# A change to a kernel

A Trainium2 kernel in Tile for eight cores. Each change is traced through the code before it is run; then its result is given, and at the end why.

## The inputs

From the reference program:

~~~python
D_MODEL = 1024
BATCH = 1
SEQ = 256
DEPTH = 2
HEAD_DIM = 64
N_HEADS = D_MODEL // HEAD_DIM
N_HEADS_A = N_HEADS // 2
N_HEADS_B = N_HEADS - N_HEADS_A
WIDTH_A = N_HEADS_A * HEAD_DIM
WIDTH_B = N_HEADS_B * HEAD_DIM
CHUNK = 128
Q_BLOCK = 128
CONV_WIDTH = 3
CONV_DIM = D_MODEL
D_FF = ((8 * D_MODEL // 3 + 127) // 128) * 128
MACARON_WEIGHT = 0.5
N_SUB = 3
N_EVEN = (DEPTH + 1) // 2
N_ODD = DEPTH // 2
EPS = 1e-6
kernel_name = "hybrid_gmlp_stickbreak_shortconv_macaron_adaln"
_drawn_inputs = setup_float32
def setup_float32(seed: int = 0) -> dict:
    key = jax.random.key(0)
    ks = jax.random.split(key, 18)
    f32 = jnp.float32
    D = D_MODEL
    def nrm(k, shape, fan_in):
        return jax.random.normal(k, shape, f32) * (fan_in ** -0.5)
    return {
        "x": jax.random.normal(ks[0], (BATCH, SEQ, D), f32),
        "c": jax.random.normal(ks[1], (BATCH, D), f32),
        "mod_w": nrm(ks[2], (DEPTH, D, 3 * N_SUB * D), D) * 0.5,
        "mod_b": 0.02 * jax.random.normal(ks[3], (DEPTH, 3 * N_SUB * D), f32),
        "norm_g": 1.0 + 0.02 * jax.random.normal(ks[4], (DEPTH, N_SUB, D), f32),
        "ffn_w_gate": nrm(ks[5], (DEPTH, 2, D, D_FF), D),
        "ffn_w_up": nrm(ks[6], (DEPTH, 2, D, D_FF), D),
        "ffn_w_down": nrm(ks[7], (DEPTH, 2, D_FF, D), D_FF),
        "hy_w_in": nrm(ks[8], (N_EVEN, D, 2 * WIDTH_A + 3 * WIDTH_B), D),
        "hy_w_out": nrm(ks[9], (N_EVEN, WIDTH_A + WIDTH_B, D), WIDTH_A + WIDTH_B),
        "gm_vnorm_g": 1.0 + 0.02 * jax.random.normal(ks[10], (N_EVEN, WIDTH_A), f32),
        "gm_w_s": nrm(ks[11], (N_EVEN, N_HEADS_A, CHUNK, CHUNK), CHUNK),
        "gm_b_s": 1.0 + 0.02 * jax.random.normal(ks[12], (N_EVEN, N_HEADS_A, CHUNK), f32),
        "sc_w_in": nrm(ks[13], (N_ODD, D, 3 * CONV_DIM), D),
        "sc_conv_w": nrm(ks[14], (N_ODD, CONV_WIDTH, CONV_DIM), CONV_WIDTH),
        "sc_w_out": nrm(ks[15], (N_ODD, CONV_DIM, D), CONV_DIM),
        "final_norm_g": 1.0 + 0.02 * jax.random.normal(ks[16], (D,), f32),
    }
def setup_float32(seed=0):
    import zlib
    import numpy as np
    out = dict(_drawn_inputs(seed))
    spreads = {}
    factors = {'norm_g': 3.909, 'gm_vnorm_g': 8.0, 'gm_b_s': 8.0, 'final_norm_g': 2.86}
    for name, (base, spread) in spreads.items():
        noise = np.random.default_rng([zlib.crc32(name.encode()), seed]).standard_normal(out[name].shape)
        drawn = base * np.exp(spread * noise) if base else spread * noise
        out[name] = __import__('jax').numpy.asarray(drawn.astype(out[name].dtype))
    for name, factor in factors.items():
        out[name] = (out[name] * factor).astype(out[name].dtype)
    return out
def setup_inputs():
    return {k: jnp.asarray(v).astype(jnp.bfloat16) for k, v in setup_float32(0).items()}
~~~

## The kernel

This version passes the check below.

~~~python
import ml_dtypes
import concourse.bass as bass
from concourse import mybir
AX = ("core_a", "core_b", "hbm")
BF = mybir.dt.bfloat16
F32 = mybir.dt.float32
I32 = mybir.dt.int32
ACTF = mybir.ActivationFunctionType
ALU = mybir.AluOpType
EPS = 1e-6
RT2 = 0.7071067811865476
RC, RB, RD = 0.375520930155361, -3.3344021456118926, 4.997370068788901
def input_shard_spec():
    return {
        "c": (None, AX),
        "mod_w": (None, AX, None),
        "ffn_w_gate": (None, None, None, AX),
        "ffn_w_up": (None, None, None, AX),
        "ffn_w_down": (None, None, AX, None),
        "gm_vnorm_g": (None, AX),
        "gm_w_s": (None, AX, None, None),
        "gm_b_s": (None, AX, None),
        "sc_conv_w": (None, None, AX),
        "sc_w_out": (None, AX, None),
    }
NP = 2
PT = 256 // NP
TO = PT // 8
NE = PT + TO
FF = 352
CH = [(0, 128), (128, 128), (256, 96)]
GROUPS = [list(range(8))]
WARM0 = 22
FREE = 10
LATE = 26
def kernel(tc, ins, outs):
    nc = tc.nc
    with (
        tc.manual_schedule(),
        tc.sbuf_pool(name="w", bufs=1) as wp,
        tc.sbuf_pool(name="work", bufs=2) as sp,
        tc.psum_pool(name="ps", bufs=1) as pp,
    ):
        build(tc, nc, ins, outs, wp, sp, pp)
def build(tc, nc, ins, outs, wp, sp, pp):
    out = outs[0]
    DMA = mybir.DependencyInfo(mybir.DependencyClass.Sync, mybir.DependencyReason.DATA)
    FW = [(wp.tile([128, 8, FF], BF, name=f"wg{n}"), wp.tile([128, 8, FF], BF, name=f"wu{n}"),
           wp.tile([128, 3, 1024], BF, name=f"wd{n}")) for n in range(3)]
    FW.append(FW[0])
    hq = wp.tile([128, 8, 128], BF, name="hq")
    hk = wp.tile([128, 8, 128], BF, name="hk")
    hv = wp.tile([128, 8, 128], BF, name="hv")
    ho = wp.tile([128, 1024], BF, name="ho")
    scw = wp.tile([128, 3, 8, 128], BF, name="scw")
    sco = wp.tile([128, 1024], BF, name="sco")
    wsr = wp.tile([128, 128], BF, name="wsr")
    gcol = wp.tile([128, 1], BF, name="gcol")
    bsr = wp.tile([1, 128], BF, name="bsr")
    idg = wp.tile([128, 192], BF, name="idg")
    cw = wp.tile([128, 3], BF, name="cw")
    vec0 = wp.tile([72, 128], BF, name="vec0")
    vec1 = wp.tile([72, 128], BF, name="vec1")
    vecn = wp.tile([56, 128], BF, name="vecn")
    csb = wp.tile([128, 1], BF, name="csb")
    xs = wp.tile([128, 2, 1024], BF, name="xs")
    xo = wp.tile([TO, NP, 1024], BF, name="xo")
    loads = []
    issued = []
    hold = []
    P = {}
    def dma(o, i):
        d = nc.sync.dma_start(out=o, in_=i)
        gates = [hold.pop()] if hold else []
        if len(issued) >= FREE:
            gates.append(issued[-(3 if len(issued) < LATE else 2)])
        for g in gates:
            tc.add_manual_dep(d.ins, g.ins.name, DMA, reason="pace loads")
        issued.append(d)
        return d
    def need(key):
        while any(k == key for k, _ in loads):
            loads.pop(0)[1]()
    def q(key, f):
        loads.append((key, f))
    modw_tiles = {}
    def load_mod(l, parts):
        for part in parts:
            def f(part=part):
                t = sp.tile([128, 1024], BF, name="modw", bufs=5)
                modw_tiles[l, part] = t
                dma(t[:], ins["mod_w"][l, :, part * 1024:(part + 1) * 1024])
            q(f"m{l}{part}", f)
    def load_gu(n, between=None):
        l, s = divmod(n, 2)
        g, u, _ = FW[n]
        for h in range(2):
            if h and between is not None:
                between(1)
            for nm, t in (("ffn_w_gate", g), ("ffn_w_up", u)):
                q(f"gu{n}", lambda nm=nm, t=t, h=h: dma(
                    t[:, h * 4:(h + 1) * 4, :],
                    ins[nm][l, s, h * 512:(h + 1) * 512, :].rearrange("(k p) f -> p k f", p=128)))
    def load_d(n):
        l, s = divmod(n, 2)
        d = FW[n][2]
        for k in range(2):
            q(f"d{n}", lambda k=k: dma(d[:, k, :], ins["ffn_w_down"][l, s, k * 128:k * 128 + 128, :]))
        q(f"d{n}", lambda: dma(d[0:96, 2, :], ins["ffn_w_down"][l, s, 256:352, :]))
    def load_hy():
        W = ins["hy_w_in"][0, :, :].rearrange("(k p) f -> p k f", p=128)
        for t, c0, base in ((hq, 0, 1024), (hk, 0, 1536), (hq, 64, 0), (hv, 0, 2048), (hv, 64, 512)):
            q("hy", lambda t=t, c0=c0, base=base: dma(t[:, :, c0:c0 + 64], W[:, :, bass.ds(P["id"] * 64 + base, 64)]))
    def load_ho():
        q("ho", lambda: dma(ho[64:128, :], ins["hy_w_out"][0, bass.ds(P["id"] * 64, 64), :]))
        q("ho", lambda: dma(ho[0:64, :], ins["hy_w_out"][0, bass.ds(P["id"] * 64 + 512, 64), :]))
    def load_sc():
        W = ins["sc_w_in"][0, :, :].rearrange("(k p) f -> p k f", p=128)
        for g in (1, 2, 0):
            for h in range(2):
                q("sc", lambda g=g, h=h: dma(scw[:, g, h * 4:h * 4 + 4, :], W[:, h * 4:h * 4 + 4, bass.ds(P["id"] * 128 + g * 1024, 128)]))
        q("sc", lambda: dma(cw[:], ins["sc_conv_w"][0, :, :].rearrange("j p -> p j")))
        q("so", lambda: dma(sco[:], ins["sc_w_out"][0, :, :]))
    def load_x(j):
        q(f"x{j}", lambda: dma(xs[:, j, :], ins["x"][0, j * 128:(j + 1) * 128, :]))
    load_mod(0, [0, 1])
    load_x(0)
    load_gu(0, load_x)
    load_mod(0, [2])
    load_d(0)
    load_mod(0, [3, 4])
    load_hy()
    load_mod(0, [5])
    load_ho()
    load_mod(0, [6, 7, 8])
    load_gu(1)
    load_d(1)
    load_mod(1, range(6))
    load_gu(2)
    load_d(2)
    load_sc()
    load_mod(1, [6, 7, 8])
    load_gu(3)
    load_d(3)
    nc.scalar.dma_start(out=csb[:], in_=ins["c"][0:1, :].rearrange("a p -> p a"))
    nc.scalar.preload_act_table(ACTF.Silu)
    need("x0")
    nc.sync.dma_start(out=vec0[:], in_=ins["mod_b"][0:1, :].rearrange("a (r p) -> (a r) p", p=128))
    nc.sync.dma_start(out=vecn[0:48, :], in_=ins["norm_g"][:, :, :].flatten().rearrange("(r p) -> r p", p=128))
    nc.sync.dma_start(out=vecn[48:56, :], in_=ins["final_norm_g"][:].rearrange("(r p) -> r p", p=128))
    for _ in range(1):
        loads.pop(0)[1]()
    ident = wp.tile([128, 128], BF, name="ident")
    ones = wp.tile([128, 128], BF, name="ones")
    epsr = wp.tile([128, TO], BF, name="epsr")
    maskb = wp.tile([128, 256], F32, name="maskb")
    mincl = wp.tile([128, 128], F32, name="mincl")
    nc.gpsimd.memset(ident[:], 1.0)
    nc.gpsimd.affine_select(out=ident[:], in_=ident[:], compare_op=ALU.is_equal, fill=0.0, base=0,
                            pattern=[[-1, 128]], channel_multiplier=1)
    nc.vector.memset(ones[:], 1.0)
    hi = float(ml_dtypes.bfloat16(1024 * EPS / 128))
    nc.vector.memset(epsr[:], hi)
    nc.vector.memset(epsr[0:1, :], hi + (1024 * EPS - 128 * hi))
    nc.vector.memset(hk[:, :, 64:128], 0.0)
    NS = 6
    hrt = {(i, X): wp.tile([128, 8 + (X == 0), 8, TO], BF, name=f"hr{i}_{X}") for i in range(1, NS) for X in range(NP)}
    h0 = [wp.tile([128, 8, NE if X == 0 else PT], BF, name=f"h0_{X}") for X in range(NP)]
    rrt = {(i, X): wp.tile([128, 8 + (X == 0), TO], F32, name=f"rr{i}_{X}") for i in range(NS) for X in range(NP)}
    arecv = {(i, X): wp.tile([128, 8, 8, TO], BF, name=f"ar{i}_{X}") for i in range(NS) for X in range(NP)}
    MG = [(0, [0, 1]), (0, [2]), (0, [3, 4]), (0, [5]), (0, [6, 7, 8]), (1, [0, 1, 2]), (1, [3, 4, 5]), (1, [6, 7, 8])]
    mrecv = [wp.tile([128, 8, 8 * len(g)], F32, name=f"mr{j}") for j, (_, g) in enumerate(MG)]
    fin = [wp.tile([PT, 1024], BF, name=f"fin{X}") for X in range(NP)]
    finr = [wp.tile([PT, 1], F32, name=f"finr{X}") for X in range(NP)]
    xpt = [pp.tile([128, 8, TO], F32, name=f"xp{X}") for X in range(NP)]
    xp = [t[:] for t in xpt]
    shared = [t[:, 0:8] for t in (*hrt.values(), *(rrt[k] for k in hrt))] + [t[:] for t in (*arecv.values(), *mrecv, *fin, *finr)]
    with tc.collective(replica_groups=GROUPS, shared_outs=shared, sems=len(shared)) as cc:
        sems = list(cc.sems)
        def allgather(dst, src, pat):
            r = sems.pop(0)
            inc = cc.remote_dma_broadcast_einops(dst, src, remote_sem=r, repeat=pat)
            cc.wait_inc(r, inc, acquire=[dst])
        def alltoall(dst, src):
            r = sems.pop(0)
            inc = cc.remote_dma_broadcast_einops(
                dst[:].rearrange("p s k t -> p s (k t)"), src[:].rearrange("p s k t -> p s (k t)"),
                remote_sem=r, rearrange="R p S f -> S p R f")
            cc.wait_inc(r, inc, acquire=[dst[:]])
        def rsq(x, shape, tag, y, col=False):
            a = sp.tile(shape, F32, name=f"rs_a{tag}")
            v = nc.vector
            v.tensor_scalar(out=y.bitcast(I32), in0=x.bitcast(I32), scalar1=-0.5, scalar2=1597463007.0, op0=ALU.mult, op1=ALU.add)
            yield
            if col:
                v.tensor_scalar(out=a[:], in0=y, scalar1=y, scalar2=x, op0=ALU.mult, op1=ALU.mult)
                yield
                v.tensor_scalar(out=a[:], in0=a[:], scalar1=RB, scalar2=a[:], op0=ALU.add, op1=ALU.mult)
                yield
                v.tensor_scalar(out=y, in0=a[:], scalar1=RD, scalar2=y, op0=ALU.add, op1=ALU.mult)
            else:
                v.tensor_tensor(out=a[:], in0=y, in1=y, op=ALU.mult)
                yield
                v.tensor_tensor(out=a[:], in0=a[:], in1=x, op=ALU.mult)
                yield
                v.scalar_tensor_tensor(out=a[:], in0=a[:], scalar=RB, in1=a[:], op0=ALU.add, op1=ALU.mult)
                yield
                tip[0] = v.scalar_tensor_tensor(out=y, in0=a[:], scalar=RD, in1=y, op0=ALU.add, op1=ALU.mult)
        tip = [None]
        def drain(g):
            for _ in g:
                pass
        def steps(g, n):
            for _ in range(n):
                next(g, None)
        M = [wp.tile([128, 72], F32, name=f"M{l}") for l in range(2)]
        GS = [wp.tile([128, 24], F32, name=f"GS{l}") for l in range(2)]
        GT = [wp.tile([128, 24], F32, name=f"GT{l}") for l in range(2)]
        MB = [wp.tile([128, 72], F32, name=f"MB{l}") for l in range(2)]
        NG = wp.tile([128, 56], F32, name="NG")
        cond = wp.tile([128, 1], BF, name="cond")
        nc.scalar.activation(cond[:], csb[:], ACTF.Silu)
        def gtile():
            return pp.tile([128, 3, NE], F32, name="g", tag="g", bufs=5)
        def vec_t(dst, src, n, scale):
            p = pp.tile([128, 128], F32, name="s", tag="s")
            nc.tensor.matmul(p[:, 0:n], src[0:n, :], ident[0:n, 0:n], start=True, stop=True)
            nc.scalar.activation(dst[:, 0:n], p[:, 0:n], ACTF.Copy, scale=scale)
        def mod_send(j, g=False):
            l, parts = MG[j]
            n = 8 * len(parts)
            p = gtile()[:, 0, :] if g else pp.tile([128, 128], F32, name="s", tag="s")[:]
            for a, part in enumerate(parts):
                need(f"m{l}{part}")
                w = modw_tiles[l, part]
                for kt in range(8):
                    m = nc.tensor.matmul(p[:, a * 8 + kt:a * 8 + kt + 1], w[:, kt * 128:(kt + 1) * 128], cond[:], start=True, stop=True)
                    if j == 0 and a == 1 and kt == 2:
                        hold.append(m)
            s = wp.tile([128, n], F32, name=f"ms{j}")
            e = nc.scalar.activation(s[:], p[:, 0:n], ACTF.Copy)
            allgather(mrecv[j][:], s[:], "R p n -> S p R n")
            return e
        def mod_recv(j):
            l, parts = MG[j]
            c0, n = parts[0] * 8, 8 * len(parts)
            t = sp.tile([128, 32], F32, name="modsum")
            nc.vector.tensor_reduce(out=t[:, 0:n], in_=mrecv[j][:].rearrange("p r n -> p n r"), axis=mybir.AxisListType.X, op=ALU.add)
            nc.vector.tensor_tensor(out=M[l][:, c0:c0 + n], in0=t[:, 0:n], in1=MB[l][:, c0:c0 + n], op=ALU.add)
            for part in parts:
                s, kind = divmod(part, 3)
                m = M[l][:, part * 8:(part + 1) * 8]
                i = l * 3 + s
                if kind == 0:
                    if i == 1:
                        nc.vector.tensor_copy(hrt[i, 0][:, 8, :, 0:2], m.unsqueeze(2).to_broadcast([128, 8, 2]))
                    else:
                        nc.vector.tensor_copy(hrt[i, 0][:, 8, :, 0] if i else h0[0][:, :, PT], m)
                elif kind == 1:
                    nc.vector.scalar_tensor_tensor(out=GS[l][:, s * 8:s * 8 + 8], in0=m, scalar=1.0,
                                                   in1=NG[:, i * 8:i * 8 + 8], op0=ALU.add, op1=ALU.mult)
                else:
                    nc.vector.tensor_scalar(out=GT[l][:, s * 8:s * 8 + 8], in0=m, scalar1=(1.0 if s == 1 else 0.5), scalar2=None, op0=ALU.mult)
        def warm(n):
            p = gtile()
            for _ in range(n):
                nc.tensor.matmul(p[:, 0, 0:128], ones[:], ones[:], start=True, stop=True)
        warm(WARM0)
        mod_send(0)
        need("gu0")
        P["id"] = nc.sync.partition_id()
        for j in range(NP):
            dma(xo[:, j, :], ins["x"][0, bass.ds(P["id"] * TO + j * PT, TO), :])
        nc.sync.dma_start(out=gcol[64:128, :], in_=ins["gm_vnorm_g"][0:1, :].rearrange("a p -> p a"))
        nc.sync.dma_start(out=bsr[:], in_=ins["gm_b_s"][0, 0:1, :])
        nc.sync.dma_start(out=vec1[:], in_=ins["mod_b"][1:2, :].rearrange("a (r p) -> (a r) p", p=128))
        need("m02")
        nc.sync.dma_start(out=wsr[:], in_=ins["gm_w_s"][0, 0, :, :])
        need("hy")
        warm(4)
        vec_t(MB[0], vec0, 72, 1.0)
        vec_t(NG, vecn, 56, 32.0 * RC)
        xT = [None] * 4
        sq0 = [sp.tile([128, 8, 128], BF, name=f"sq0{j}", bufs=1) for j in range(2)]
        nc.vector.memset(h0[0][:, :, PT:NE], 0.0)
        nc.vector.memset(rrt[0, 0][:, 8, :], 1.0)
        def xpose(j):
            for hf in range(2):
                xT[j * 2 + hf] = p = pp.tile([128, 4, 128], F32, name="g", tag="g", bufs=5)
                for k4 in range(4):
                    kt = hf * 4 + k4
                    nc.tensor.matmul(p[:, k4, :], xs[:, j, kt * 128:(kt + 1) * 128], ident[:], start=True, stop=True)
            for hf in range(2):
                nc.scalar.activation(sq0[j][:, hf * 4:hf * 4 + 4, :], xT[j * 2 + hf][:], ACTF.Square)
        def scale0(j):
            for hf in range(2):
                g = GS[0][:, hf * 4:hf * 4 + 4].unsqueeze(2).to_broadcast([128, 4, 128])
                nc.vector.tensor_tensor(out=h0[j][:, hf * 4:hf * 4 + 4, 0:128], in0=xT[j * 2 + hf][:], in1=g, op=ALU.mult)
        xpose(0)
        mod_recv(0)
        scale0(0)
        warm(8)
        def stat0(j):
            p = pp.tile([128, 128], F32, name="s", tag="s")[:]
            nc.tensor.matmul(p, ones[:], epsr[:].unsqueeze(1).to_broadcast([128, 8, TO]), start=True, stop=False)
            for kt in range(8):
                nc.tensor.matmul(p, ones[:], sq0[j][:, kt, :], start=False, stop=(kt == 7))
            return rsq(p, [128, 128], "0", rrt[0, j][:, 0:8, :].rearrange("p s t -> p (s t)"))
        drain(stat0(0))
        for i in range(1, NS):
            nc.gpsimd.memset(hrt[i, 0][:, 8, :, :], 0.0)
            nc.gpsimd.memset(rrt[i, 0][:, 8, :], 1.0)
        nc.gpsimd.memset(rrt[1, 0][:, 8, 1:2], RT2)
        nc.gpsimd.memset(maskb[:], 0.0)
        nc.gpsimd.affine_select(out=maskb[:, 128:256], in_=maskb[:, 128:256], compare_op=ALU.is_gt, fill=-30000.0, base=0,
                                pattern=[[-1, 128]], channel_multiplier=1)
        nc.gpsimd.memset(mincl[:], 1.0)
        nc.gpsimd.affine_select(out=mincl[:], in_=mincl[:], compare_op=ALU.is_ge, fill=0.0, base=0,
                                pattern=[[1, 128]], channel_multiplier=-1)
        def ncol(i, X):
            return NE if X == 0 else PT
        def hrhs(i, X, kt):
            return h0[X][:, kt, :] if i == 0 else hrt[i, X][:, :, kt, :]
        def rrow(i, X, a=None):
            r = rrt[i, X][:].rearrange("p s t -> p (s t)")
            return r if a is None else r.unsqueeze(1).to_broadcast([128, a, ncol(i, X)])
        def outproj(i, X, parts, stat=None, early=5):
            l, s = divmod(i, 3)
            snd = sp.tile([128, 8, 8, TO], BF, name="snd", bufs=2)
            nw = iter(())
            np_ = min(len(parts), 3)
            grp = ((0, 3), (3, 3), (6, 2))
            ps = [pp.tile([128, dn, PT], F32, name="g", tag="g", bufs=5) for _, dn in grp]
            def mm(gi, aa):
                d0, dn = grp[gi]
                for k4 in range(dn):
                    for a in aa:
                        w, r = parts[a]
                        nc.tensor.matmul(ps[gi][:, k4, :], w(d0 + k4), r, start=(a == 0 and k4 == 0), stop=(a == np_ - 1),
                                         skip_group_check=True)
            first, last = (range(np_ - 1), range(np_ - 1, np_)) if np_ > 1 else (range(1), None)
            for gi in range(3):
                mm(gi, first)
                if gi == 1 and stat is not None:
                    nw = stat()
            steps(nw, early)
            for gi, (d0, dn) in enumerate(grp):
                if last is not None:
                    mm(gi, last)
                if gi == 0:
                    for k4 in range(dn):
                        nc.scalar.activation(snd[:, :, k4, :], ps[0][:, k4, :].rearrange("p (s t) -> p s t", s=8), ACTF.Copy,
                                             scale=GT[l][:, s * 8 + k4:s * 8 + k4 + 1])
                else:
                    g = GT[l][:, s * 8 + d0:s * 8 + d0 + dn].unsqueeze(1).unsqueeze(3).to_broadcast([128, 8, dn, TO])
                    tip[0] = nc.vector.tensor_tensor(out=snd[:, :, d0:d0 + dn, :], in0=ps[gi][:].rearrange("p k (s t) -> p s k t", s=8),
                                            in1=g, op=ALU.mult)
            alltoall(arecv[i, X], snd)
            drain(nw)
        def red(i, X, nl=1):
            for s in range(8):
                nc.tensor.matmul(xp[X].rearrange("p k t -> p (k t)"), ident[:],
                                 arecv[i, X][:, s, :, :].rearrange("p k t -> p (k t)"),
                                 start=False, stop=(s == 7), skip_group_check=True)
            hb = sp.tile([128, 8, TO], BF, name="hb")
            if i < 5:
                l, s = divmod(i + 1, 3)
                g = GS[l][:, s * 8:s * 8 + 8]
            else:
                g = NG[:, 48:56]
            tip[0] = nc.vector.tensor_tensor(out=hb[:], in0=xp[X], in1=g.unsqueeze(2).to_broadcast([128, 8, TO]), op=ALU.mult)
            sq = sp.tile([128, 8, TO], BF, name="sq")
            e = nc.scalar.activation(sq[:], xp[X], ACTF.Square)
            if i < 5:
                allgather(hrt[i + 1, X][:, 0:8].rearrange("p s k t -> p s (k t)"), hb[:].rearrange("p k t -> p (k t)"),
                          "R p f -> S p R f")
            return sq, hb, e
        def stat(i, X, sq, e, nl=0):
            p = pp.tile([128, 128], F32, name="s", tag="s")
            st = p[:, 0:TO]
            nc.tensor.matmul(st, ones[:], epsr[:], start=True, stop=False)
            for kt in range(8):
                nc.tensor.matmul(st, ones[:], sq[:, kt, :], start=False, stop=(kt == 7))
            y = sp.tile([128, TO], F32, name="rs_y")
            def gen():
                yield from rsq(st, [128, TO], "n", y[:])
                allgather(rrt[i, X][:, 0:8], y[:], "R p t -> S p R t")
            return gen()
        tA = {}
        def ffn_in(n, i, X, hook, mid=None, at=None):
            need(f"gu{n}")
            wg, wu, wd = FW[n]
            act = sp.tile([128, 3, PT], BF, name="act")
            N = ncol(i, X)
            ps = [gtile() for _ in CH]
            ts = [None] * 3
            sgs = [None] * 3
            def mm(c, a, kts, merged):
                c0, cn = CH[c]
                w = (wg, wu)[a]
                for kt in kts:
                    nc.tensor.matmul(ps[c][0:cn, a, 0:N], w[:, kt, c0:c0 + cn], hrhs(i, X, kt),
                                     start=(kt == 0 and not (merged and a)), stop=(kt == 7), skip_group_check=merged)
            def ev1(c):
                cn = CH[c][1]
                ts[c] = t = sp.tile([128, 2, NE], F32, name=f"t{c}_{X}", bufs=1)
                if X == 0:
                    tA[c] = t
                nc.vector.tensor_tensor(out=t[0:cn, :, 0:N], in0=ps[c][0:cn, 0:2, 0:N], in1=rrow(i, X, 2)[0:cn], op=ALU.mult)
                sgs[c] = sp.tile([128, PT], F32, name="sg", bufs=3)
                return nc.scalar.activation(sgs[c][0:cn, :], t[0:cn, 0, 0:PT], ACTF.Silu, bias=tA[c][0:cn, 0, PT:PT + 1])
            def ev2(c):
                cn = CH[c][1]
                nc.vector.scalar_tensor_tensor(out=act[0:cn, c, :], in0=ts[c][0:cn, 1, 0:PT], scalar=tA[c][0:cn, 1, PT:PT + 1],
                                               in1=sgs[c][0:cn, :], op0=ALU.add, op1=ALU.mult)
            first = i == 0 and X == 0
            if first:
                for c in range(3):
                    mm(c, 0, range(4), True)
                mid()
                for a, k in ((1, range(4)), (0, range(4, 8))):
                    for c in range(3):
                        mm(c, a, k, True)
                g = stat0(1)
            for c in range(3):
                if first:
                    mm(c, 1, range(4, 8), True)
                else:
                    mm(c, 0, range(8), False)
                    mm(c, 1, range(8), False)
                e = ev1(c)
                if c == 0:
                    e0 = e
                if c:
                    ev2(c - 1)
                if c == at and not first:
                    mid()
            hook()
            ev2(2)
            if first:
                drain(g)
            need(f"d{n}")
            return [(lambda dt, c=c, cn=cn: wd[0:cn, c, dt * 128:(dt + 1) * 128], act[0:cn, c, :])
                    for c, (c0, cn) in enumerate(CH)] + [e0]
        qT = wp.tile([128, 256], BF, name="qT")
        kT = wp.tile([128, 256], BF, name="kT")
        va = wp.tile([128, 2, 128], BF, name="va")
        wcT = wp.tile([128, 128], BF, name="wcT")
        nc.gpsimd.memset(qT[:], 0.0)
        def hy_prep():
            p = gtile()
            nc.tensor.matmul(p[:, 0, 0:128], wsr[:], ident[:], start=True, stop=True)
            nc.vector.tensor_tensor(out=wcT[:], in0=p[:, 0, 0:128], in1=mincl[:], op=ALU.mult)
            gcf = wp.tile([128, 1], F32, name="gcf")
            nc.gpsimd.memset(idg[:], 0.0)
            nc.gpsimd.tensor_copy(gcf[64:128, :], gcol[64:128, :])
            nc.gpsimd.tensor_copy(idg[:, 0:128], ident[:])
            nc.gpsimd.tensor_scalar(out=idg[64:128, 128:192], in0=ident[64:128, 64:128], scalar1=gcf[64:128, :], scalar2=None, op0=ALU.mult)
        class Hy:
            def __init__(self, i, X):
                self.i, self.X, self.N = i, X, ncol(i, X)
                self.tk = slice(X * 128, X * 128 + 128)
                self.t = sp.tile([128, 3, NE], F32, name=f"th{X}", bufs=1)
                if X == 0:
                    tA["h"] = self.t
                self.b = tA["h"]
                self.nS = X + 1
                self.L = self.nS * 128
            def m(self, j):
                if j == 2:
                    p = self.p2 = gtile()
                else:
                    if j == 0:
                        self.p = gtile()
                    p = self.p
                for kt in range(8):
                    nc.tensor.matmul(p[:, j, 0:self.N], (hq, hk, hv)[j][:, kt, :], hrhs(self.i, self.X, kt), start=(kt == 0), stop=(kt == 7))
            def ev_v(self):
                t, b, N = self.t, self.b, self.N
                nc.vector.tensor_tensor(out=t[:, 2, 0:N], in0=self.p2[:, 2, 0:N], in1=rrow(self.i, self.X), op=ALU.mult)
                self.uv = sp.tile([128, 2, PT], F32, name="uv")
                self.er = sp.tile([128, 2, PT], F32, name="er")
                self.vT = sp.tile([128, PT], BF, name="vT")
                nc.scalar.activation(self.er[64:128, 0, :], t[64:128, 2, 0:PT], ACTF.Erf, scale=RT2, bias=b[64:128, 2, PT + 1:PT + 2])
                nc.gpsimd.tensor_scalar(out=self.uv[64:128, 0, :], in0=t[64:128, 2, 0:PT], scalar1=b[64:128, 2, PT:PT + 1], scalar2=None, op0=ALU.add)
                nc.gpsimd.tensor_scalar(out=self.vT[0:64, :], in0=t[0:64, 2, 0:PT], scalar1=b[0:64, 2, PT:PT + 1], scalar2=None, op0=ALU.add)
            def ev_qk(self):
                t, b, N, X = self.t, self.b, self.N, self.X
                nc.vector.tensor_tensor(out=t[:, 0:2, 0:N], in0=self.p[:, 0:2, 0:N], in1=rrow(self.i, X, 2), op=ALU.mult)
                nc.scalar.activation(kT[:, self.tk], t[:, 1, 0:PT], ACTF.Identity, bias=b[:, 1, PT:PT + 1])
                nc.vector.tensor_scalar(out=qT[0:64, self.tk], in0=t[0:64, 0, 0:PT], scalar1=b[0:64, 0, PT:PT + 1], scalar2=0.125,
                                        op0=ALU.add, op1=ALU.mult)
                nc.gpsimd.tensor_scalar(out=self.uv[64:128, 1, :], in0=t[64:128, 0, 0:PT], scalar1=b[64:128, 0, PT:PT + 1], scalar2=0.5,
                                        op0=ALU.add, op1=ALU.mult)
            def gv(self):
                nc.vector.scalar_tensor_tensor(out=self.vT[64:128, :], in0=self.er[64:128, 0, :], scalar=1.0, in1=self.uv[64:128, 0, :],
                                               op0=ALU.add, op1=ALU.mult)
            def z(self):
                L = self.L
                zz = pp.tile([128, 4, 128], F32, name="g", tag="g", bufs=5)
                z = zz[:].rearrange("p a b -> p (a b)")
                nc.tensor.matmul(z[:, 0:L], qT[:, self.tk], kT[:, 0:L], start=True, stop=True)
                self.zm = sp.tile([128, 256], F32, name="zm")
                nc.vector.tensor_tensor(out=self.zm[:, 0:L], in0=z[:, 0:L], in1=maskb[:, 256 - L:256], op=ALU.add)
                self.an = sp.tile([128, 256], F32, name="an")
                self.sg = sp.tile([128, 256], F32, name="sgz")
                nc.scalar.activation(self.an[:, 0:L], self.zm[:, 0:L], ACTF.Sigmoid, scale=-1.0)
            def sgz(self):
                nc.scalar.activation(self.sg[:, 0:self.L], self.zm[:, 0:self.L], ACTF.Sigmoid)
            def tv(self):
                q = pp.tile([128, 4, 128], F32, name="g", tag="g", bufs=5)
                self.pq = q[:].rearrange("p a b -> p (a b)")
                nc.tensor.matmul(self.pq[:, 0:192], self.vT[:], idg[:], start=True, stop=True)
                self.vss = sp.tile([128, 1], F32, name="vss")
                vj = sp.tile([128, 64], F32, name="vj")
                nc.scalar.activation(vj[:], self.pq[:, 64:128], ACTF.Square, accum_out=self.vss[:])
            def scan(self):
                L, an = self.L, self.an
                pr = sp.tile([128, 256], F32, name="pr")
                nc.gpsimd.memset(pr[:, L - 1:L], 1.0)
                nc.vector.tensor_tensor_scan(out=pr[:, 0:L - 1][:, ::-1], data0=an[:, 1:L][:, ::-1], data1=an[:, 1:L][:, ::-1],
                                             initial=1.0, op0=ALU.mult, op1=ALU.bypass)
                self.pr = pr
            def norm(self):
                v = self.vss
                nc.vector.tensor_scalar(out=v[:], in0=v[:], scalar1=4 * 64 * EPS, scalar2=None, op0=ALU.add)
                self.rv = sp.tile([128, 1], F32, name="rv")
                return rsq(v[:], [128, 1], "v", self.rv[:], col=True)
            def eu(self):
                nc.scalar.activation(self.er[64:128, 1, :], self.t[64:128, 0, 0:PT], ACTF.Erf, scale=RT2, bias=self.b[64:128, 0, PT + 1:PT + 2])
            def wt(self):
                L, nS = self.L, self.nS
                w = sp.tile([128, 256], BF, name="wat")
                nc.vector.tensor_tensor(out=w[:, 0:L], in0=self.pr[:, 0:L], in1=self.sg[:, 0:L], op=ALU.mult)
                pw = pp.tile([128, 4, 128], F32, name="g", tag="g", bufs=5)
                for bk in range(nS):
                    nc.tensor.matmul(pw[:, bk, :], w[:, bk * 128:(bk + 1) * 128], ident[:], start=True, stop=True)
                nc.scalar.activation(va[:, self.X, 0:64], self.pq[:, 0:64], ACTF.Copy)
                self.wT = sp.tile([128, 2, 128], BF, name="wT")
                nc.scalar.activation(self.wT[:, 0:nS, :], pw[:, 0:nS, :], ACTF.Copy)
            def vnorm(self):
                nc.vector.tensor_scalar(out=va[:, self.X, 64:128], in0=self.pq[:, 128:192], scalar1=self.rv[:], scalar2=8.0 * RC,
                                        op0=ALU.mult, op1=ALU.mult)
            def gu(self):
                self.g2 = sp.tile([128, PT], F32, name="g2")
                nc.vector.scalar_tensor_tensor(out=self.g2[64:128, :], in0=self.er[64:128, 1, :], scalar=1.0, in1=self.uv[64:128, 1, :],
                                               op0=ALU.add, op1=ALU.mult)
            def mix(self):
                nS = self.nS
                py = gtile()
                for bk in range(nS):
                    nc.tensor.matmul(py[0:64, 1, 0:128], va[:, bk, 0:64], self.wT[:, bk, :], start=(bk == 0), stop=(bk == nS - 1))
                self.y = sp.tile([128, 128], BF, name="ymix")
                nc.scalar.activation(self.y[0:64, :], py[0:64, 1, 0:128], ACTF.Copy)
                self.pm = pm = gtile()
                nc.tensor.matmul(pm[:, 2, 0:128], ones[0:1, :], bsr[:], start=True, stop=False)
                nc.tensor.matmul(pm[:, 2, 0:128], va[:, self.X, :], wcT[:], start=False, stop=True)
            def out(self):
                nc.vector.tensor_tensor(out=self.y[64:128, :], in0=self.pm[64:128, 2, 0:128], in1=self.g2[64:128, :], op=ALU.mult)
                y = self.y
                return [(lambda dt: ho[:, dt * 128:(dt + 1) * 128], y[:])]
        cx = wp.tile([128, 258], BF, name="cx")
        nc.gpsimd.memset(cx[:, 0:2], 0.0)
        cdg = wp.tile([128, 3, 128], BF, name="cdg")
        def sc_prep():
            need("sc")
            cwf = sp.tile([128, 3], F32, name="cwf")
            nc.gpsimd.tensor_copy(cwf[:], cw[:])
            for j in range(3):
                nc.gpsimd.tensor_scalar(out=cdg[:, j, :], in0=ident[:], scalar1=cwf[:, j:j + 1], scalar2=None, op0=ALU.mult)
        def sc_in(i, X, hook):
            N = ncol(i, X)
            p = gtile()
            p2 = gtile()
            t = sp.tile([128, 3, NE], F32, name=f"th{X}", bufs=1)
            if X == 0:
                tA["s"] = t
            b = tA["s"]
            for j, g in enumerate((1, 2, 0)):
                for kt in range(8):
                    nc.tensor.matmul((p2 if j == 2 else p)[:, j, 0:N], scw[:, g, kt, :], hrhs(i, X, kt), start=(kt == 0), stop=(kt == 7))
            nc.vector.tensor_tensor(out=t[:, 0:2, 0:N], in0=p[:, 0:2, 0:N], in1=rrow(i, X, 2), op=ALU.mult)
            cs = sp.tile([128, PT], F32, name="cs")
            nc.scalar.activation(cs[:], t[:, 0, 0:PT], ACTF.Identity, bias=b[:, 0, PT:PT + 1])
            nc.vector.tensor_tensor(out=t[:, 2, 0:N], in0=p2[:, 2, 0:N], in1=rrow(i, X), op=ALU.mult)
            o = 2 + X * PT
            nc.vector.scalar_tensor_tensor(out=cx[:, o:o + PT], in0=t[:, 1, 0:PT], scalar=b[:, 1, PT:PT + 1], in1=cs[:], op0=ALU.add, op1=ALU.mult)
            hook()
            pc = gtile()
            for j in range(3):
                nc.tensor.matmul(pc[:, 0, 0:PT], cdg[:, j, :], cx[:, o - 2 + j:o - 2 + j + PT], start=(j == 0), stop=(j == 2))
            y = sp.tile([128, PT], BF, name="ymix")
            nc.vector.scalar_tensor_tensor(out=y[:], in0=t[:, 2, 0:PT], scalar=b[:, 2, PT:PT + 1], in1=pc[:, 0, 0:PT], op0=ALU.add, op1=ALU.mult)
            need("so")
            return [(lambda dt: sco[:, dt * 128:(dt + 1) * 128], y[:])]
        def inproj(i, X, hook, **kw):
            if i in (0, 2, 3, 5):
                return ffn_in({0: 0, 2: 1, 3: 2, 5: 3}[i], i, X, hook, **kw)
            return sc_in(i, X, hook)
        def final(X, sq, hb):
            p0 = pp.tile([128, 128], F32, name="s", tag="s")
            st = p0[0:TO, 0:1]
            nc.tensor.matmul(st, epsr[:], ones[:, 0:1], start=True, stop=False)
            for kt in range(8):
                nc.tensor.matmul(st, sq[:, kt, :], ones[:, 0:1], start=False, stop=(kt == 7))
            fs = sp.tile([TO, 1024], BF, name="fs")
            ps = []
            for hf in range(2):
                p = pp.tile([128, 4, 128], F32, name="g", tag="g", bufs=5)
                for k4 in range(4):
                    nc.tensor.matmul(p[0:TO, k4, :], hb[:, hf * 4 + k4, :], ident[:], start=True, stop=True)
                ps.append(p)
            nc.scalar.activation(fs[:, 0:512], ps[0][0:TO, :, :].rearrange("p a b -> p (a b)"), ACTF.Copy)
            nc.vector.tensor_copy(fs[:, 512:1024], ps[1][0:TO, :, :].rearrange("p a b -> p (a b)"))
            allgather(fin[X][:], fs[:], "R t f -> S (R t) f")
            y = sp.tile([TO, 1], F32, name="rs_yf")
            drain(rsq(st, [TO, 1], "f", y[:], col=True))
            allgather(finr[X][:], y[:], "R t o -> S (R t) o")
            fo = xs[:, X, :]
            def recv():
                nc.vector.tensor_scalar(out=fo, in0=fin[X][:], scalar1=finr[X][:], scalar2=None, op0=ALU.mult)
                nc.sync.dma_start(out=out[0, X * PT:(X + 1) * PT, :], in_=fo)
            return recv
        def nohook():
            return None
        def first():
            xpose(1)
            scale0(1)
        def own():
            for X in range(NP):
                for kt in range(8):
                    nc.tensor.matmul(xp[X][:, kt, :], xo[:, X, kt * 128:(kt + 1) * 128], ident[0:TO, 0:TO],
                                     start=(kt == 0), stop=True, skip_group_check=True)
        pa = inproj(0, 0, own, mid=first)
        mod_send(1)
        need("hy")
        pb = inproj(0, 1, lambda: mod_send(2), mid=lambda: mod_recv(1), at=0)
        outproj(0, 0, pa)
        mod_recv(2)
        outproj(0, 1, pb)
        nc.scalar.preload_act_table_set("sigmoid_and_others")
        R = [None, None]
        warm(14)
        R[0] = red(0, 0)
        hold.append(tip[0])
        need("m05")
        warm(8)
        drain(stat(1, 0, R[0][0], R[0][2]))
        hold.append(tip[0])
        need("ho")
        hy_prep()
        warm(6)
        R[1] = red(0, 1)
        A, B = Hy(1, 0), Hy(1, 1)
        A.m(2)
        n = stat(1, 1, R[1][0], R[1][2])
        A.m(0)
        A.m(1)
        drain(n)
        hold.append(tip[0])
        need("gu1")
        mod_send(3)
        A.ev_v()
        A.ev_qk()
        A.gv()
        A.z()
        A.tv()
        A.sgz()
        B.m(2)
        A.eu()
        A.scan()
        n = A.norm()
        steps(n, 2)
        B.m(0)
        A.wt()
        drain(n)
        A.vnorm()
        A.gu()
        B.m(1)
        B.ev_v()
        A.mix()
        mod_send(4)
        yA = A.out()
        mod_recv(3)
        B.ev_qk()
        B.gv()
        B.z()
        B.tv()
        outproj(1, 0, yA)
        hold.append(tip[0])
        need("d1")
        B.sgz()
        B.eu()
        B.scan()
        n = B.norm()
        steps(n, 2)
        B.wt()
        drain(n)
        B.vnorm()
        mod_recv(4)
        R[0] = red(1, 0)
        B.gu()
        B.mix()
        yB = B.out()
        nc.scalar.preload_act_table(ACTF.Silu)
        outproj(1, 1, yB, lambda: stat(2, 0, R[0][0], R[0][2]), 0)
        need("so")
        warm(14)
        for i in range(2, 6):
            def hookB():
                if i > 2:
                    R[1] = red(i - 1, 1)
                if i == 2:
                    vec_t(MB[1], vec1, 72, 1.0)
                    mod_send(5, True)
                    mod_send(6, True)
                    need("d3")
                if i == 4:
                    mod_send(7, True)
                    warm(14)
            def redB():
                R[1] = red(1, 1)
            def stB():
                return stat(i, 1, R[1][0], R[1][2])
            def hookA():
                R[0] = red(i, 0)
                if i == 4:
                    warm(14)
            pa = inproj(i, 0, hookB, **({"mid": redB, "at": 1} if i == 2 else {}))
            outproj(i, 0, pa, stB)
            if i in (2, 3, 4):
                mod_recv(i + 3)
            if i == 3:
                sc_prep()
            pb = inproj(i, 1, hookA)
            outproj(i, 1, pb, (lambda: stat(i + 1, 0, R[0][0], R[0][2])) if i < 5 else None)
            if i == 4:
                warm(10)
            if i == 5:
                fA = final(0, R[0][0], R[0][1])
        sq, hb, _ = red(5, 1)
        fB = final(1, sq, hb)
        fA()
        fB()
~~~

## The check

Each version is built for the chip and then run in the instruction-level simulator with its race detector on. The run must end, and the outputs must be finite and agree with the reference within bounds. A version can fail by a data race, a semaphore race, a deadlock, NaN or inf, wrong values, a read of memory that it has not written, or a refusal by the build. The simulator fills memory that was never written with NaN and refuses most reads of bytes that still belong to an earlier tile. Tile gives a tile its slot at its first write; tiles of one tag take their slots in the order in which the code first writes them, while other ready work may be reordered; a deadlock over slots is found when the kernel is built.

## Change 1, to the kernel above

~~~diff
--- before.py
+++ after.py
@@ -134,8 +134,9 @@
     load_ho()
     load_mod(0, [6, 7, 8])
     load_gu(1)
+    load_mod(1, [0, 1, 2])
     load_d(1)
-    load_mod(1, range(6))
+    load_mod(1, [3, 4, 5])
     load_gu(2)
     load_d(2)
     load_sc()
@@ -244,23 +245,36 @@
         def mod_recv(j):
             l, parts = MG[j]
             c0, n = parts[0] * 8, 8 * len(parts)
+            v = nc.vector if j < 3 else nc.gpsimd
             t = sp.tile([128, 32], F32, name="modsum")
-            nc.vector.tensor_reduce(out=t[:, 0:n], in_=mrecv[j][:].rearrange("p r n -> p n r"), axis=mybir.AxisListType.X, op=ALU.add)
-            nc.vector.tensor_tensor(out=M[l][:, c0:c0 + n], in0=t[:, 0:n], in1=MB[l][:, c0:c0 + n], op=ALU.add)
+            m0 = M[l][:, c0:c0 + n]
+            if j < 3:
+                v.tensor_reduce(out=t[:, 0:n], in_=mrecv[j][:].rearrange("p r n -> p n r"), axis=mybir.AxisListType.X, op=ALU.add)
+                v.tensor_tensor(out=m0, in0=t[:, 0:n], in1=MB[l][:, c0:c0 + n], op=ALU.add)
+            else:
+                r = mrecv[j]
+                v.tensor_tensor(out=r[:, 0:4], in0=r[:, 0:4], in1=r[:, 4:8], op=ALU.add)
+                v.tensor_tensor(out=r[:, 0:2], in0=r[:, 0:2], in1=r[:, 2:4], op=ALU.add)
+                v.tensor_tensor(out=r[:, 0], in0=r[:, 0], in1=MB[l][:, c0:c0 + n], op=ALU.add)
+                v.tensor_tensor(out=m0, in0=r[:, 0], in1=r[:, 1], op=ALU.add)
             for part in parts:
                 s, kind = divmod(part, 3)
                 m = M[l][:, part * 8:(part + 1) * 8]
                 i = l * 3 + s
                 if kind == 0:
                     if i == 1:
-                        nc.vector.tensor_copy(hrt[i, 0][:, 8, :, 0:2], m.unsqueeze(2).to_broadcast([128, 8, 2]))
+                        v.tensor_copy(hrt[i, 0][:, 8, :, 0:2], m.unsqueeze(2).to_broadcast([128, 8, 2]))
                     else:
-                        nc.vector.tensor_copy(hrt[i, 0][:, 8, :, 0] if i else h0[0][:, :, PT], m)
+                        v.tensor_copy(hrt[i, 0][:, 8, :, 0] if i else h0[0][:, :, PT], m)
                 elif kind == 1:
-                    nc.vector.scalar_tensor_tensor(out=GS[l][:, s * 8:s * 8 + 8], in0=m, scalar=1.0,
-                                                   in1=NG[:, i * 8:i * 8 + 8], op0=ALU.add, op1=ALU.mult)
+                    g, ng = GS[l][:, s * 8:s * 8 + 8], NG[:, i * 8:i * 8 + 8]
+                    if j < 3:
+                        v.scalar_tensor_tensor(out=g, in0=m, scalar=1.0, in1=ng, op0=ALU.add, op1=ALU.mult)
+                    else:
+                        v.tensor_tensor(out=g, in0=m, in1=ng, op=ALU.mult)
+                        v.tensor_tensor(out=g, in0=g, in1=ng, op=ALU.add)
                 else:
-                    nc.vector.tensor_scalar(out=GT[l][:, s * 8:s * 8 + 8], in0=m, scalar1=(1.0 if s == 1 else 0.5), scalar2=None, op0=ALU.mult)
+                    v.tensor_scalar(out=GT[l][:, s * 8:s * 8 + 8], in0=m, scalar1=(1.0 if s == 1 else 0.5), scalar2=None, op0=ALU.mult)
         def warm(n):
             p = gtile()
             for _ in range(n):
@@ -324,7 +338,7 @@
         def rrow(i, X, a=None):
             r = rrt[i, X][:].rearrange("p s t -> p (s t)")
             return r if a is None else r.unsqueeze(1).to_broadcast([128, a, ncol(i, X)])
-        def outproj(i, X, parts, stat=None, early=5):
+        def outproj(i, X, parts, stat=None, split=False):
             l, s = divmod(i, 3)
             snd = sp.tile([128, 8, 8, TO], BF, name="snd", bufs=2)
             nw = iter(())
@@ -338,15 +352,8 @@
                         w, r = parts[a]
                         nc.tensor.matmul(ps[gi][:, k4, :], w(d0 + k4), r, start=(a == 0 and k4 == 0), stop=(a == np_ - 1),
                                          skip_group_check=True)
-            first, last = (range(np_ - 1), range(np_ - 1, np_)) if np_ > 1 else (range(1), None)
-            for gi in range(3):
-                mm(gi, first)
-                if gi == 1 and stat is not None:
-                    nw = stat()
-            steps(nw, early)
-            for gi, (d0, dn) in enumerate(grp):
-                if last is not None:
-                    mm(gi, last)
+            def evac(gi):
+                d0, dn = grp[gi]
                 if gi == 0:
                     for k4 in range(dn):
                         nc.scalar.activation(snd[:, :, k4, :], ps[0][:, k4, :].rearrange("p (s t) -> p s t", s=8), ACTF.Copy,
@@ -354,7 +361,27 @@
                 else:
                     g = GT[l][:, s * 8 + d0:s * 8 + d0 + dn].unsqueeze(1).unsqueeze(3).to_broadcast([128, 8, dn, TO])
                     tip[0] = nc.vector.tensor_tensor(out=snd[:, :, d0:d0 + dn, :], in0=ps[gi][:].rearrange("p k (s t) -> p s k t", s=8),
-                                            in1=g, op=ALU.mult)
+                                                     in1=g, op=ALU.mult)
+            if np_ == 1:
+                for gi in range(3):
+                    mm(gi, range(1))
+                    if gi == 1 and stat is not None:
+                        nw = stat()
+                steps(nw, 5)
+                def rest():
+                    for gi in range(3):
+                        evac(gi)
+                    alltoall(arecv[i, X], snd)
+                    drain(nw)
+                return rest if split else rest()
+            for gi in range(3):
+                mm(gi, range(np_ - 1))
+                if gi == 1 and stat is not None:
+                    nw = stat()
+            steps(nw, 5)
+            for gi in range(3):
+                mm(gi, range(np_ - 1, np_))
+                evac(gi)
             alltoall(arecv[i, X], snd)
             drain(nw)
         def red(i, X, nl=1):
@@ -447,15 +474,15 @@
         va = wp.tile([128, 2, 128], BF, name="va")
         wcT = wp.tile([128, 128], BF, name="wcT")
         nc.gpsimd.memset(qT[:], 0.0)
+        gcf = wp.tile([128, 1], F32, name="gcf")
+        nc.gpsimd.memset(idg[:], 0.0)
+        nc.gpsimd.tensor_copy(idg[:, 0:128], ident[:])
+        nc.gpsimd.tensor_copy(gcf[64:128, :], gcol[64:128, :])
+        nc.gpsimd.tensor_scalar(out=idg[64:128, 128:192], in0=ident[64:128, 64:128], scalar1=gcf[64:128, :], scalar2=None, op0=ALU.mult)
         def hy_prep():
             p = gtile()
             nc.tensor.matmul(p[:, 0, 0:128], wsr[:], ident[:], start=True, stop=True)
             nc.vector.tensor_tensor(out=wcT[:], in0=p[:, 0, 0:128], in1=mincl[:], op=ALU.mult)
-            gcf = wp.tile([128, 1], F32, name="gcf")
-            nc.gpsimd.memset(idg[:], 0.0)
-            nc.gpsimd.tensor_copy(gcf[64:128, :], gcol[64:128, :])
-            nc.gpsimd.tensor_copy(idg[:, 0:128], ident[:])
-            nc.gpsimd.tensor_scalar(out=idg[64:128, 128:192], in0=ident[64:128, 64:128], scalar1=gcf[64:128, :], scalar2=None, op0=ALU.mult)
         class Hy:
             def __init__(self, i, X):
                 self.i, self.X, self.N = i, X, ncol(i, X)
@@ -478,22 +505,21 @@
             def ev_v(self):
                 t, b, N = self.t, self.b, self.N
                 nc.vector.tensor_tensor(out=t[:, 2, 0:N], in0=self.p2[:, 2, 0:N], in1=rrow(self.i, self.X), op=ALU.mult)
-                self.uv = sp.tile([128, 2, PT], F32, name="uv")
+                self.uv = sp.tile([128, PT], F32, name="uv")
                 self.er = sp.tile([128, 2, PT], F32, name="er")
                 self.vT = sp.tile([128, PT], BF, name="vT")
                 nc.scalar.activation(self.er[64:128, 0, :], t[64:128, 2, 0:PT], ACTF.Erf, scale=RT2, bias=b[64:128, 2, PT + 1:PT + 2])
-                nc.gpsimd.tensor_scalar(out=self.uv[64:128, 0, :], in0=t[64:128, 2, 0:PT], scalar1=b[64:128, 2, PT:PT + 1], scalar2=None, op0=ALU.add)
-                nc.gpsimd.tensor_scalar(out=self.vT[0:64, :], in0=t[0:64, 2, 0:PT], scalar1=b[0:64, 2, PT:PT + 1], scalar2=None, op0=ALU.add)
+                nc.scalar.activation(self.vT[:], t[:, 2, 0:PT], ACTF.Identity, bias=b[:, 2, PT:PT + 1])
             def ev_qk(self):
                 t, b, N, X = self.t, self.b, self.N, self.X
                 nc.vector.tensor_tensor(out=t[:, 0:2, 0:N], in0=self.p[:, 0:2, 0:N], in1=rrow(self.i, X, 2), op=ALU.mult)
                 nc.scalar.activation(kT[:, self.tk], t[:, 1, 0:PT], ACTF.Identity, bias=b[:, 1, PT:PT + 1])
                 nc.vector.tensor_scalar(out=qT[0:64, self.tk], in0=t[0:64, 0, 0:PT], scalar1=b[0:64, 0, PT:PT + 1], scalar2=0.125,
                                         op0=ALU.add, op1=ALU.mult)
-                nc.gpsimd.tensor_scalar(out=self.uv[64:128, 1, :], in0=t[64:128, 0, 0:PT], scalar1=b[64:128, 0, PT:PT + 1], scalar2=0.5,
+                nc.gpsimd.tensor_scalar(out=self.uv[64:128, :], in0=t[64:128, 0, 0:PT], scalar1=b[64:128, 0, PT:PT + 1], scalar2=0.5,
                                         op0=ALU.add, op1=ALU.mult)
             def gv(self):
-                nc.vector.scalar_tensor_tensor(out=self.vT[64:128, :], in0=self.er[64:128, 0, :], scalar=1.0, in1=self.uv[64:128, 0, :],
+                nc.vector.scalar_tensor_tensor(out=self.vT[64:128, :], in0=self.er[64:128, 0, :], scalar=1.0, in1=self.vT[64:128, :],
                                                op0=ALU.add, op1=ALU.mult)
             def z(self):
                 L = self.L
@@ -543,7 +569,7 @@
                                         op0=ALU.mult, op1=ALU.mult)
             def gu(self):
                 self.g2 = sp.tile([128, PT], F32, name="g2")
-                nc.vector.scalar_tensor_tensor(out=self.g2[64:128, :], in0=self.er[64:128, 1, :], scalar=1.0, in1=self.uv[64:128, 1, :],
+                nc.vector.scalar_tensor_tensor(out=self.g2[64:128, :], in0=self.er[64:128, 1, :], scalar=1.0, in1=self.uv[64:128, :],
                                                op0=ALU.add, op1=ALU.mult)
             def mix(self):
                 nS = self.nS
@@ -632,7 +658,7 @@
                     nc.tensor.matmul(xp[X][:, kt, :], xo[:, X, kt * 128:(kt + 1) * 128], ident[0:TO, 0:TO],
                                      start=(kt == 0), stop=True, skip_group_check=True)
         pa = inproj(0, 0, own, mid=first)
-        mod_send(1)
+        mod_send(1, True)
         need("hy")
         pb = inproj(0, 1, lambda: mod_send(2), mid=lambda: mod_recv(1), at=0)
         outproj(0, 0, pa)
@@ -649,6 +675,7 @@
         hold.append(tip[0])
         need("ho")
         hy_prep()
+        vec_t(MB[1], vec1, 72, 1.0)
         warm(6)
         R[1] = red(0, 1)
         A, B = Hy(1, 0), Hy(1, 1)
@@ -656,44 +683,46 @@
         n = stat(1, 1, R[1][0], R[1][2])
         A.m(0)
         A.m(1)
+        mod_send(3, True)
+        A.ev_v()
+        A.ev_qk()
+        A.gv()
+        steps(n, 3)
+        A.z()
+        A.tv()
+        A.sgz()
         drain(n)
         hold.append(tip[0])
         need("gu1")
-        mod_send(3)
-        A.ev_v()
-        A.ev_qk()
-        A.gv()
-        A.z()
-        A.tv()
-        A.sgz()
+        need("m12")
         B.m(2)
         A.eu()
         A.scan()
         n = A.norm()
-        steps(n, 2)
+        steps(n, 1)
         B.m(0)
+        B.m(1)
         A.wt()
         drain(n)
         A.vnorm()
+        mod_recv(3)
         A.gu()
-        B.m(1)
+        A.mix()
+        yA = A.out()
         B.ev_v()
-        A.mix()
-        mod_send(4)
-        yA = A.out()
-        mod_recv(3)
         B.ev_qk()
         B.gv()
+        ev = outproj(1, 0, yA, split=True)
+        mod_send(4)
         B.z()
         B.tv()
-        outproj(1, 0, yA)
+        ev()
         hold.append(tip[0])
-        need("d1")
         B.sgz()
         B.eu()
         B.scan()
         n = B.norm()
-        steps(n, 2)
+        steps(n, 1)
         B.wt()
         drain(n)
         B.vnorm()
@@ -702,18 +731,20 @@
         B.gu()
         B.mix()
         yB = B.out()
+        n = stat(2, 0, R[0][0], R[0][2])
         nc.scalar.preload_act_table(ACTF.Silu)
-        outproj(1, 1, yB, lambda: stat(2, 0, R[0][0], R[0][2]), 0)
-        need("so")
+        ev = outproj(1, 1, yB, split=True)
+        drain(n)
+        hold.append(tip[0])
+        need("d1")
+        ev()
         warm(14)
         for i in range(2, 6):
             def hookB():
                 if i > 2:
                     R[1] = red(i - 1, 1)
                 if i == 2:
-                    vec_t(MB[1], vec1, 72, 1.0)
                     mod_send(5, True)
-                    mod_send(6, True)
                     need("d3")
                 if i == 4:
                     mod_send(7, True)
@@ -724,6 +755,8 @@
                 return stat(i, 1, R[1][0], R[1][2])
             def hookA():
                 R[0] = red(i, 0)
+                if i == 2:
+                    mod_send(6, True)
                 if i == 4:
                     warm(14)
             pa = inproj(i, 0, hookB, **({"mid": redB, "at": 1} if i == 2 else {}))
~~~

### Trace

1. Hunks in order.
- Loads: `m10 m11 m12` move before `d1`; `m13 m14 m15` follow it (tag `modw`, 5 slots).
- `mod_recv`: for j ≥ 3, GpSimd works in place in `mrecv[j]` and writes `M`, `GS`, `GT` and column 8 of `hrt[i,0]`.
- `outproj`: `early` gives way to `split`; evacuation and `alltoall` may be deferred (`snd`, three `g` tiles).
- `idg`/`gcf` construction moves out of `hy_prep`.
- `uv` becomes `[128, PT]`; `vT` is written by ScalarE, and `gv` works in place.
- `mod_send(1)` and `mod_send(3)` take `g` instead of `s`; `vec_t(MB[1])` moves earlier.
- Hybrid block reordered; `need("m12")` added, `need("d1")` moved, `need("so")` dropped.
- `mod_send(6)` moves to `hookA` of i=2.

2. Is the GpSimd sum right? `mrecv[j]` is `[128, 8, n]`, with n = 8 for j=3 and 24 for j=4..7. The first add leaves r0+r4 to r3+r7 in rows 0..3. The second leaves the even total in row 0 and the odd total in row 1. `r[:, 0]` then gains `MB`, and `m0` is row 0 plus row 1: all eight rows and the bias once. `GS` is m·ng, then plus ng, which equals (m+1)·ng. j ≥ 3 starts at parts `(0,[5])`, so the i==1 two-column copy still runs on VectorE.

3. Are these operands legal on GpSimd, and ordered? All are SBUF tiles; `mrecv`, `M`, `MB`, `NG`, `GS`, `GT` are fp32. The Trainium skill's GPSIMD page warns that consecutive Pool instructions are no barrier between Q7 cores. Here each result is read at its own partitions, so each core reads only its own 16. The remote rows are covered by `cc.wait_inc(r, inc, acquire=[dst])` before the first add. Each `mrecv[j]` receives one broadcast, so no later remote write meets the in-place sums. Column 8 of `hrt` lies outside the shared `t[:, 0:8]`.

4. Do the values arrive before use in code order? `mod_recv(3)` writes `GT[0]` 8:16 before `ev()` of `outproj(1, 0, ...)`. `mod_recv(4)` stays before `red(1, 0)`, which reads `GS[0]` 16:24. `mod_recv(5)` follows `outproj(2,0)` and precedes `red(2,0)` in `hookA`; its send is in `hookB` of i=2. `mod_recv(6)` runs at i=3, after the send now in `hookA` of i=2, and before `red(3,0)`. `MB[1]` is filled after `hy_prep`, from `vec1`, whose DMA is printed before `need("m02")`. No new name is read before its writer.

5. `modw` slots: can a load wait on a reader it blocks? Indices: m00..m08 = 0..8, m10..m15 = 9..14, m16..m18 = 15..17. At `need("m12")`, m10 takes m04's slot (read by `mod_send(2)`), m11 takes m05's (`mod_send(3, True)`, already printed), and m12 takes m06's. m06 is read by `mod_send(4)`, which comes later. So the SP queue stands at m12 until TensorE reaches `mod_send(4)`. What does TensorE need before that? m06..m08 precede `gu1` in the queue; `hq`, `hk`, `hv`, `ho`, `wsr`, `bsr` are older too. The next sync load behind m12 is `d1`, wanted by the FFN later. Between these points no collective is issued: `drain(n)` comes before `need("m12")`, and the `alltoall` sits in `ev()`, after `mod_send(4)`. So there is no cycle, whichever queue carries the sends.

6. The second such wait is in `need("d3")`, after `mod_send(5)`. m13, m14, m15 take the slots of m07, m08, m10, all read by then. m16 and m17 take m11 and m12. m18 takes m13, read by `mod_send(6)` in `hookA`, later. Behind m18 are only `gu3` and `d3`; `gu2`, `d2`, `sc`, `so` stand ahead. Before `mod_send(6)` TensorE needs `gu1` and `d1`, loaded earlier. The collectives of that span do not wait on m18's data. Can building accept a load whose slot is freed by a reader traced later? In the passing version `need("so")` issued m15 into m10's slot before `mod_send(5)` was traced: the identical shape, and it built. The remaining doubt would be a collective issued on the SP queue between m18 and `mod_send(6)`; the printed lines do not name that queue, but the old m15 wait likewise spanned `red(1, 1)`'s broadcast without harm.

7. PSUM `g`, five banks. In `inproj(0,0)`: three `ps` plus two `xpose(1)` tiles make five, all with readers printed before `mod_send(1, True)`. Hybrid: `p2A`, `pA`, `mod_send(3)`, `zzA`, `pqA`; then `p2B`, `pB`, `pwA` while `pqA` lives. `A.vnorm()` ends `pqA` before `py` and `pm`, giving `p2B`, `pB`, `pwA`, `py`, `pm`: five, with `pwA` read by the `wT` copy. `A.out`, `B.ev_v` and `B.ev_qk` then release. The split `outproj` holds three, `B.z` and `B.tv` make five, and `ev()` frees three before `B.wt` asks for one. The second split holds three with `py` and `pm` already read. Each sixth writer waits only on readers printed before it.

8. Tag `s`, one bank. `vec_t` is evacuated before `stat(1,1)`; `steps(n, 3)` performs the third op, the last reader of `st`. `mod_send(4)` follows and is copied by ScalarE; the later `stat(2,0)` follows that. This closes.

9. Split `outproj`: single-part matmuls were issued as `range(1)` before, and are still. `rest` closes over `ps`, `snd`, `nw`; with no `stat`, `nw` is an empty iterator. `rsq` yields four times, so five `next` calls finish it and its allgather. Multi-part order is unchanged. Semaphore pops follow the same code on every core, and their total number is unchanged.

10. `hold`: after the first `ev()` an entry stays, and another is added before `need("d1")`; `hold.pop()` gives the newer to the first load and the older to the second. Both name VectorE instructions already traced, so no backward edge forms.

11. `idg` now builds before `inproj(0,0)`. `gcol[64:128]` has its DMA printed before `need("m02")`, and `ident` precedes. `gcf[64:128]` alone is read. This is sound.

12. `vT`: ScalarE Identity with bias column PT on 128 partitions; lower half equals the old add, upper half the old `uv` row 0, now rounded to bf16 before `gv`. `er` and `b` are unchanged. `in1=vT` equals `out` element for element. One extra bf16 rounding of a value that is rounded to bf16 anyway is small. `uv` is written by `ev_qk` before `gu`.

13. Forecast: no fault was followed to a failure. The riskiest new access is the m18 load into m13's slot, closed by `mod_send(6, True)` in `hookA`, reached by TensorE with only `gu1` and `d1`. The next is the in-place sum in `mrecv`, closed by `acquire=[dst]`. A pass is expected, with a slot deadlock as the residual risk.

Verdict before the run: it passes the check (chance of passing: 83 in 100).

### Result

The version passed the check.

## Why change 1 passed

A near version deadlocked:

~~~text
concourse.bass_interp.DeadlockException: Deadlock detected!
Tile s_797 (needed by I-798, InstMatmult from kernel.py::238) is waiting for a slot of tag 's' (without tag= or offset=, a tile's tag is its name) of pool 'ps' (bufs=1); all of that tag's slots are held by s_769.
If the tiles on a line above must be live at the same time, raise bufs= for their tag or give some of them another tag.
Core 0, ins I-799, InstMatmult from kernel.py::238 deadlocked waiting for instruction I-798, InstMatmult from kernel.py::238 to start in instruction I-799
[cut]
~~~

From that version to this one:

~~~diff
--- before.py
+++ after.py
@@ -366,8 +366,12 @@
                 for gi in range(3):
                     mm(gi, range(1))
+                    if gi == 1 and stat is not None:
+                        nw = stat()
+                steps(nw, 5)
                 def rest():
                     for gi in range(3):
                         evac(gi)
                     alltoall(arecv[i, X], snd)
+                    drain(nw)
                 return rest if split else rest()
             for gi in range(3):
@@ -680,5 +684,5 @@
         A.m(0)
         A.m(1)
-        mod_send(3)
+        mod_send(3, True)
         A.ev_v()
         A.ev_qk()
~~~

The tightest place is the single `s` slot (`bufs=1`). `n = stat(1, 1, ...)` writes its sums into an `s` tile. The generator's last read of that tile is the third operation of `rsq`, and it now runs only at `steps(n, 3)`, after `A.ev_v()`, `A.ev_qk()` and `A.gv()`. `mod_send(3, True)` is traced in between and takes a `g` tile, so TensorE needs no `s` slot there.

The near version wrote `mod_send(3)`, which asks for tag `s`. The message says that a matmul, I-798, needs `s_797` while `s_769` holds the only slot; by the hunk headers line 238 is the matmul of `mod_send`, and `mod_send(3)` is its only call that asks for tag `s` while an older `s` tile, that of `stat(1, 1)`, still has reads to come.

By the code the circle closes. The matmul waits for VectorE's `rsq` reads. Those sit behind `A.gv()`, which needs the Erf of `A.ev_v()`. That Erf stands on ScalarE behind `mod_send(3)`'s copy, which waits for the matmul. The other hunk has no part in this circle: it restores `stat` and its `drain(nw)` in the single-part path of `outproj`, where only the later calls of i=4 pass a `stat`. Without it `rrt[4, 1]` and `rrt[5, 0]` would never be sent, a separate fault.

The deciding rule, from the message and the code, is that a one-slot tag frees only after its holder's last reader, and that under `tc.manual_schedule()` each engine issues its instructions in the order written. In the kernel before change 1, `drain(n)` stood before `mod_send(3)` and protected the same call. The five `g` banks suffice for the added tile, as the pass shows.

The trace in hindsight. The forecast was right. Steps 7 and 8 decide it. Step 7 counts `mod_send(3)` among the `g` tiles (`p2A`, `pA`, `mod_send(3)`, `zzA`, `pqA`: five), and step 8 has `steps(n, 3)` perform the last read of `st`. Neither asks what an `s` tile between `stat(1, 1)` and that read would do, so the guard is listed but not explained.

The pass settles for the checker the doubt of step 6, the m18 load in the slot of m13, which leaned on the old m15 precedent and on an unprinted queue for collectives. It also settles the extra bf16 rounding of step 12. Behaviour on a chip is not run.

To carry over. When a generator's remaining reads of a one-slot PSUM tile are moved later, list every tile of that tag first written between its matmuls and its last read, and follow each engine's queue to see whether that read waits on the newcomer.
